# Stick-breaking attention: softplus-and-sum weights replaced by sigmoids and a running product, with new hand-offs between engines

A Trainium2 kernel in raw Bass, reviewed for correctness before it was run.

## The reference

~~~python
import math
import jax, jax.numpy as jnp
from jax import lax
import numpy as np
D_MODEL = 1024
BATCH = 1
SEQ = 1024
DEPTH = 1
DEC_BATCH = 1
DEC_SEQ = 64
PAST_LEN = 2048
CHUNK = 64
Q_BLOCK = 128
MIX_WIDTH = D_MODEL
DIFF_WIDTH = MIX_WIDTH // 2
SB_WIDTH = MIX_WIDTH - DIFF_WIDTH
DIFF_HEADS = 4
DIFF_QK_DIM = 64
DIFF_V_DIM = DIFF_WIDTH // DIFF_HEADS
DIFF_QK_WIDTH = DIFF_HEADS * 2 * DIFF_QK_DIM
SB_HEADS = 8
SB_HEAD_DIM = SB_WIDTH // SB_HEADS
IN_WIDTH = 2 * DIFF_QK_WIDTH + DIFF_WIDTH + 3 * SB_WIDTH
D_FF = -(-8 * D_MODEL // (3 * 256)) * 256
RMS_EPS = 1e-6
NEG_INF = -1e30
kernel_name = 'hymba_diff_stickbreak_stream_step'
def _rms_norm(x, g):
    xf = x.astype(jnp.float32)
    y = xf * lax.rsqrt(jnp.mean(xf * xf, axis=-1, keepdims=True) + RMS_EPS)
    return (y * g.astype(jnp.float32)).astype(x.dtype)
def _alibi_slopes():
    return jnp.exp2(-8.0 / DIFF_HEADS * jnp.arange(1, DIFF_HEADS + 1, dtype=jnp.float32))
def _lambda_init(layer):
    return 0.8 - 0.6 * math.exp(-0.3 * layer)
def _project(n, w_in):
    B, T, _ = n.shape
    qkv = n @ w_in.astype(n.dtype)
    o1 = DIFF_QK_WIDTH
    o2 = o1 + DIFF_QK_WIDTH
    o3 = o2 + DIFF_WIDTH
    o4 = o3 + SB_WIDTH
    o5 = o4 + SB_WIDTH
    qd = qkv[..., :o1].reshape(B, T, DIFF_HEADS, 2 * DIFF_QK_DIM)
    kd = qkv[..., o1:o2].reshape(B, T, DIFF_HEADS, 2 * DIFF_QK_DIM)
    vd = qkv[..., o2:o3].reshape(B, T, DIFF_HEADS, DIFF_V_DIM)
    qs = qkv[..., o3:o4].reshape(B, T, SB_HEADS, SB_HEAD_DIM)
    ks = qkv[..., o4:o5].reshape(B, T, SB_HEADS, SB_HEAD_DIM)
    vs = qkv[..., o5:].reshape(B, T, SB_HEADS, SB_HEAD_DIM)
    return qd, kd, vd, qs, ks, vs
def _diff_attention(q, k, v, q_pos, k_pos, lam, lam_init, subln_g):
    B, Tq = q.shape[0], q.shape[1]
    Tk = k.shape[1]
    qf = q.astype(jnp.float32).reshape(B, Tq, DIFF_HEADS, 2, DIFF_QK_DIM)
    kf = k.astype(jnp.float32).reshape(B, Tk, DIFF_HEADS, 2, DIFF_QK_DIM)
    s = jnp.einsum('bqhmd,bkhmd->bhmqk', qf, kf) * (DIFF_QK_DIM ** -0.5)
    dist = jnp.abs(q_pos[:, None] - k_pos[None, :]).astype(jnp.float32)
    bias = -_alibi_slopes()[:, None, None] * dist
    visible = (k_pos[None, :] // CHUNK) <= (q_pos[:, None] // CHUNK)
    s = jnp.where(visible, s + bias[None, :, None], NEG_INF)
    p = jax.nn.softmax(s, axis=-1)
    a = p[:, :, 0] - lam * p[:, :, 1]
    o = jnp.einsum('bhqk,bkhd->bqhd', a, v.astype(jnp.float32))
    o = o * lax.rsqrt(jnp.mean(o * o, axis=-1, keepdims=True) + RMS_EPS)
    o = o * subln_g.astype(jnp.float32) * (1.0 - lam_init)
    return o.reshape(B, Tq, DIFF_WIDTH)
def _stick_breaking(q, k, v, q_pos, k_pos):
    B, Tq = q.shape[0], q.shape[1]
    z = jnp.einsum('bqhd,bkhd->bhqk', q.astype(jnp.float32), k.astype(jnp.float32)) * (SB_HEAD_DIM ** -0.5)
    causal = k_pos[None, :] < q_pos[:, None]
    log_keep = jnp.where(causal, jax.nn.log_sigmoid(-z), 0.0)
    after = lax.cumsum(log_keep, axis=3, reverse=True) - log_keep
    a = jnp.where(causal, jnp.exp(jax.nn.log_sigmoid(z) + after), 0.0)
    o = jnp.einsum('bhqk,bkhd->bqhd', a, v.astype(jnp.float32))
    return o.reshape(B, Tq, SB_WIDTH)
def _swiglu(h, g, w_gate, w_up, w_down):
    n = _rms_norm(h, g)
    dt = n.dtype
    return (jax.nn.silu(n @ w_gate.astype(dt)) * (n @ w_up.astype(dt))) @ w_down.astype(dt)
def setup_inputs(seed: int = 0) -> dict:
    key = jax.random.key(seed)
    ks = jax.random.split(key, 20)
    f32 = jnp.float32
    nrm = lambda k, shape, scale: jax.random.normal(k, shape, f32) * scale
    return {
        'x_prompt': nrm(ks[0], (BATCH, SEQ, D_MODEL), 1.0),
        'x_sample': nrm(ks[1], (DEC_BATCH, DEC_SEQ, D_MODEL), 1.0),
        'cache_diff_k': nrm(ks[2], (DEPTH, DEC_BATCH, PAST_LEN, DIFF_HEADS, 2 * DIFF_QK_DIM), 1.0),
        'cache_diff_v': nrm(ks[3], (DEPTH, DEC_BATCH, PAST_LEN, DIFF_HEADS, DIFF_V_DIM), 1.0),
        'cache_sb_k': nrm(ks[4], (DEPTH, DEC_BATCH, PAST_LEN, SB_HEADS, SB_HEAD_DIM), 1.0),
        'cache_sb_v': nrm(ks[5], (DEPTH, DEC_BATCH, PAST_LEN, SB_HEADS, SB_HEAD_DIM), 1.0),
        'norm_attn_g': 1.0 + nrm(ks[6], (DEPTH, D_MODEL), 0.02),
        'w_in': nrm(ks[7], (DEPTH, D_MODEL, IN_WIDTH), D_MODEL ** -0.5),
        'lambda_q1': nrm(ks[8], (DEPTH, DIFF_QK_DIM), 0.1),
        'lambda_k1': nrm(ks[9], (DEPTH, DIFF_QK_DIM), 0.1),
        'lambda_q2': nrm(ks[10], (DEPTH, DIFF_QK_DIM), 0.1),
        'lambda_k2': nrm(ks[11], (DEPTH, DIFF_QK_DIM), 0.1),
        'diff_subln_g': 1.0 + nrm(ks[12], (DEPTH, DIFF_V_DIM), 0.02),
        'w_out': nrm(ks[13], (DEPTH, MIX_WIDTH, D_MODEL), MIX_WIDTH ** -0.5),
        'norm_ffn_g': 1.0 + nrm(ks[14], (DEPTH, D_MODEL), 0.02),
        'w_gate': nrm(ks[15], (DEPTH, D_MODEL, D_FF), D_MODEL ** -0.5),
        'w_up': nrm(ks[16], (DEPTH, D_MODEL, D_FF), D_MODEL ** -0.5),
        'w_down': nrm(ks[17], (DEPTH, D_FF, D_MODEL), D_FF ** -0.5),
        'norm_final_g': 1.0 + nrm(ks[18], (D_MODEL,), 0.02),
    }
def reference(x_prompt, x_sample, cache_diff_k, cache_diff_v, cache_sb_k, cache_sb_v,
              norm_attn_g, w_in, lambda_q1, lambda_k1, lambda_q2, lambda_k2, diff_subln_g,
              w_out, norm_ffn_g, w_gate, w_up, w_down, norm_final_g):
    xp = x_prompt
    xs = x_sample
    pos_prompt = jnp.arange(SEQ, dtype=jnp.int32)
    dec_seq = x_sample.shape[1]
    pos_sample_q = PAST_LEN + jnp.arange(dec_seq, dtype=jnp.int32)
    pos_sample_k = jnp.arange(PAST_LEN + dec_seq, dtype=jnp.int32)
    p_dk, p_dv, p_sk, p_sv = [], [], [], []
    s_dk, s_dv, s_sk, s_sv = [], [], [], []
    for l in range(DEPTH):
        lam_init = _lambda_init(l)
        lam = (jnp.exp(jnp.sum(lambda_q1[l].astype(jnp.float32) * lambda_k1[l].astype(jnp.float32)))
               - jnp.exp(jnp.sum(lambda_q2[l].astype(jnp.float32) * lambda_k2[l].astype(jnp.float32)))
               + lam_init)
        n = _rms_norm(xp, norm_attn_g[l])
        qd, kd, vd, qs, ks_, vs = _project(n, w_in[l])
        def prompt_block(b):
            start = b * Q_BLOCK
            qpos = start + jnp.arange(Q_BLOCK, dtype=jnp.int32)
            qd_b = lax.dynamic_slice_in_dim(qd, start, Q_BLOCK, axis=1)
            qs_b = lax.dynamic_slice_in_dim(qs, start, Q_BLOCK, axis=1)
            od = _diff_attention(qd_b, kd, vd, qpos, pos_prompt, lam, lam_init, diff_subln_g[l])
            osb = _stick_breaking(qs_b, ks_, vs, qpos, pos_prompt)
            return jnp.concatenate([od, osb], axis=-1)
        blocks = lax.map(prompt_block, jnp.arange(SEQ // Q_BLOCK, dtype=jnp.int32))
        mixed = jnp.transpose(blocks, (1, 0, 2, 3)).reshape(xp.shape[0], SEQ, MIX_WIDTH).astype(xp.dtype)
        hp = xp + mixed @ w_out[l].astype(xp.dtype)
        xp = hp + _swiglu(hp, norm_ffn_g[l], w_gate[l], w_up[l], w_down[l])
        p_dk.append(kd); p_dv.append(vd); p_sk.append(ks_); p_sv.append(vs)
        n = _rms_norm(xs, norm_attn_g[l])
        qd2, kd2, vd2, qs2, ks2, vs2 = _project(n, w_in[l])
        kd_all = jnp.concatenate([cache_diff_k[l].astype(kd2.dtype), kd2], axis=1)
        vd_all = jnp.concatenate([cache_diff_v[l].astype(vd2.dtype), vd2], axis=1)
        ks_all = jnp.concatenate([cache_sb_k[l].astype(ks2.dtype), ks2], axis=1)
        vs_all = jnp.concatenate([cache_sb_v[l].astype(vs2.dtype), vs2], axis=1)
        od = _diff_attention(qd2, kd_all, vd_all, pos_sample_q, pos_sample_k, lam, lam_init, diff_subln_g[l])
        osb = _stick_breaking(qs2, ks_all, vs_all, pos_sample_q, pos_sample_k)
        mixed_s = jnp.concatenate([od, osb], axis=-1).astype(xs.dtype)
        hs = xs + mixed_s @ w_out[l].astype(xs.dtype)
        xs = hs + _swiglu(hs, norm_ffn_g[l], w_gate[l], w_up[l], w_down[l])
        s_dk.append(kd2); s_dv.append(vd2); s_sk.append(ks2); s_sv.append(vs2)
    y_prompt = _rms_norm(xp, norm_final_g)
    y_sample = _rms_norm(xs, norm_final_g)
    prompt_diff_k = jnp.stack(p_dk)
    prompt_diff_v = jnp.stack(p_dv)
    prompt_sb_k = jnp.stack(p_sk)
    prompt_sb_v = jnp.stack(p_sv)
    sample_diff_k = jnp.stack(s_dk)
    sample_diff_v = jnp.stack(s_dv)
    sample_sb_k = jnp.stack(s_sk)
    sample_sb_v = jnp.stack(s_sv)
    return (y_prompt, y_sample, prompt_diff_k, prompt_diff_v, prompt_sb_k, prompt_sb_v,
            sample_diff_k, sample_diff_v, sample_sb_k, sample_sb_v)
_drawn_inputs = setup_inputs
def setup_inputs(seed=0):
    import zlib
    import numpy as np
    out = dict(_drawn_inputs(seed))
    spreads = {}
    factors = {'norm_attn_g': 2.734,
     'lambda_k1': 8.0,
     'lambda_q2': 8.0,
     'diff_subln_g': 6.046,
     'norm_ffn_g': 4.566,
     'norm_final_g': 8.402,
     'cache_diff_k': 8.0,
     'cache_diff_v': 8.0}
    for name, (base, spread) in spreads.items():
        noise = np.random.default_rng([zlib.crc32(name.encode()), seed]).standard_normal(out[name].shape)
        drawn = base * np.exp(spread * noise) if base else spread * noise
        out[name] = __import__('jax').numpy.asarray(drawn.astype(out[name].dtype))
    for name, factor in factors.items():
        out[name] = (out[name] * factor).astype(out[name].dtype)
    return out
~~~

## The kernel before

This version passed the check below.

Parts that the change does not touch are left out, as marked.

~~~python
import math
from contextlib import ExitStack
import concourse.bass as bass
from concourse import mybir
F32 = mybir.dt.float32
F32R = mybir.dt.float32r
ALU = mybir.AluOpType
ACT = mybir.ActivationFunctionType
AX = mybir.AxisListType
P = 128
CHUNK = 64
EPS = 1e-6
NEG_INF = -1e30
LAM_INIT = 0.8 - 0.6 * math.exp(-0.3 * 0)
BANK = 512
SOFTPLUS_LINEAR = 40.0
def token_tiles(seq, dec):
    return [(i * P, P) for i in range(seq // P)] + [(seq, dec)]
def split_rows(tiles, prompt, sample, i):
    t0, n = tiles[i]
    return prompt[t0:t0 + n, :] if i < len(tiles) - 1 else sample[0:n, :]
def norm_rows_act(nc, act, src, junk, sumsq, done, count):
    if count:
        act.wait_ge(done, count)
    nc.scalar.activation(junk, src, ACT.Square, accum_out=sumsq).then_inc(done, 1)
def rstd_pool(nc, pool, ms, sumsq, rstd, neg_half, width, done, count):
    nc.gpsimd.tensor_scalar(ms, sumsq, 1.0 / width, EPS, ALU.mult, ALU.add).then_inc(done, 1)
    pool.wait_ge(done, 2 * count + 1)
    nc.gpsimd.tensor_tensor(rstd, ms, neg_half, ALU.pow).then_inc(done, 1)
def project(nc, t):
    tiles = token_tiles(t["seq"], t["dec"])
    NT, T = len(tiles), t["seq"] + t["dec"]
    D = t["x_prompt"].shape[1]
    KD = D // P
    NG = t["w_in"].shape[1] // BANK
    w_in = t["w_in"].rearrange("(k p) n -> p k n", p=P)
    with ExitStack() as ctx:
        def sbuf(name, shape, dtype=F32):
            return ctx.enter_context(nc.sbuf_tensor(name, shape, dtype))
        def psum(name, shape):
            return ctx.enter_context(nc.psum_tensor(name, shape, F32))
        def sem(name):
            return ctx.enter_context(nc.semaphore(name))
# ... lines 44 to 100 left out
        def _(pool):
            def split_w(g):
                for k in range(0, KD, 1 if g else 2):
# ... lines 104 to 106 left out
                    nc.gpsimd.tensor_tensor(w_lo[g % 2][:, k], w_raw[:, g % 2, k],
                                            w_hi[g % 2][:, k].bitcast(F32), ALU.subtract).then_inc(w_lo_done, 1)
            for i in range(NT):
                n = tiles[i][1]
# ... lines 111 to 118 left out
        def _(act):
# ... lines 120 to 129 left out
            def evacuate(m):
                n = tiles[m % NT][1]
                act.wait_ge(projected, m + 1)
                if m >= 4:
                    act.wait_ge(stored[m % 4], 16 * (m // 4))
                nc.scalar.copy(out_sb[0:n, m % 4], ps_proj[0:n, m % 4]).then_inc(evacuated, 1)
                if m >= 1:
                    store(m - 1)
            square(0)
            for i in range(NT):
# ... lines 140 to 142 left out
                for j in range(2):
                    q = 2 * i + j
                    act.wait_ge(turned, q + 1)
                    nc.scalar.copy(nT_hi[:, 4 * j:4 * j + 4, t0:t0 + n], ps_turn[:, q % 4, :, 0:n]).then_inc(n_hi, 1)
                if i == 0:
                    square(1)
# ... lines 149 to 156 left out
        def _(dve):
# ... lines 158 to 163 left out
            def norm(i):
# ... lines 165 to 170 left out
                nc.vector.scalar_tensor_tensor(xn[0:n, i % 2], x_sb[0:n, i % 3], rstd[0:n, i:i + 1], g_sb[0:n],
                                               ALU.mult, ALU.mult).then_inc(normed, 1)
            def split_n(i):
                t0, n = tiles[i]
                for j in range(2):
                    q = 2 * i + j
                    dve.wait_ge(n_hi, q + 1)
                    nc.vector.tensor_tensor(nT_lo[:, 4 * j:4 * j + 4, t0:t0 + n], ps_turn[:, q % 4, :, 0:n],
                                            nT_hi[:, 4 * j:4 * j + 4, t0:t0 + n].bitcast(F32),
                                            ALU.subtract).then_inc(n_lo, 1)
            norm(0)
            for half in range(2):
# ... lines 183 to 241 left out
def attend(nc, t):
    seq, dec, past = t["seq"], t["dec"], t["past"]
    NC = seq // CHUNK + 1
    NU, ND = 8, 4
    LIVE = past + dec
    NTASK = NU * NC
    SB0 = ND * NC
    VT = seq // P + -(-LIVE // P)
    QSCALE = 64 ** -0.5
    WIDE = 256
    MASK0 = WIDE - CHUNK
    RAW, TURNED, STATS = 6, 5, 4
    DISTANCES, TABLES = 2, 11
    def keys(s):
        c = s % NC
        return CHUNK * (c + 1) if c < NC - 1 else LIVE
    def blocks(s):
        return [(b, min(P, keys(s) - b)) for b in range(0, keys(s), P)]
    def segments(s):
        n = keys(s)
        ends = list(range(BANK, n, BANK)) + [n]
# ... lines 263 to 269 left out
    PP = 4 * P
# ... lines 271 to 277 left out
    NP = len(pieces)
# ... lines 279 to 283 left out
    PROMPT = 3 * seq // PP
# ... lines 285 to 292 left out
    KD = t["w_out"].shape[0] // P
# ... lines 294 to 302 left out
    Z_WIDTH, W_WIDTH = z_slots[4] + seq, LIVE + seq
# ... lines 304 to 321 left out
    with ExitStack() as ctx:
        def sbuf(name, shape, dtype=F32):
            return ctx.enter_context(nc.sbuf_tensor(name, shape, dtype))
        def psum(name, shape):
            return ctx.enter_context(nc.psum_tensor(name, shape, F32))
        def sem(name):
            return ctx.enter_context(nc.semaphore(name))
        KW, VW, QW = seq + LIVE, VT * 2 * P, NC * P
# ... lines 330 to 365 left out
        mask_ready = sem("mask_ready")
        bias_done = sem("bias_done")
        prep_turned = sem("prep_turned")
        prep_hi = sem("prep_hi")
        prep_lo = sem("prep_lo")
        v_hi = sem("v_hi")
        v_lo = sem("v_lo")
        scored = sem("scored")
        biased = sem("biased")
        copied = sem("copied")
        max_step = sem("max_step")
        max_ready = sem("max_ready")
        clamped = sem("clamped")
        exp_done = sem("exp_done")
        kept = sem("kept")
        summed = sem("summed")
        exponents = sem("exponents")
        low_exponents = sem("low_exponents")
        weights = sem("weights")
        inv_done = sem("inv_done")
        a_turned = sem("a_turned")
        a_hi = sem("a_hi")
        a_lo = sem("a_lo")
        a_used = sem("a_used")
        o_half = sem("o_half")
        o_done = sem("o_done")
        o_stored = [sem(f"o_stored{i}") for i in range(4)]
        block = ctx.enter_context(nc.Block())
        def summed_before(s):
            return 2 * (s - SB0) + 2 * (s // NC - ND)
        def cut(s):
            return keys(s) // 2 if s % NC == NC - 1 else 0
        def is_diff(s):
            return s < SB0
        def is_sb(s):
            return SB0 <= s < NTASK
        def z(s, a=0, n=None):
            n = keys(s) - a if n is None else n
            return z_arena[:, z_at[s] + a:z_at[s] + a + n]
        def w(s, a=0, n=None):
            n = keys(s) - a if n is None else n
            return w_arena[:, w_at[s] + a:w_at[s] + a + n]
        def stat(tile, s):
            return tile[:, s % STATS:s % STATS + 1]
        steps = range(min(pieces_in), NTASK + 2)
        @block.sync
        def _(sp):
# ... lines 413 to 464 left out
            for i in range(4):
                sp.wait_ge(o_stored[i], 32 * len(range(i, NTASK, 4)))
        @block.gpsimd
        def _(pool):
            for a in (0, CHUNK):
                if a:
                    pool.wait_ge(tables, 1)
                nc.gpsimd.iota(w_arena[a:a + CHUNK, 0:LIVE], [[-1, LIVE]], base=past, channel_multiplier=1,
                               allow_small_or_imprecise_dtypes=True).then_inc(tables, 1)
            def make_tables():
                made = DISTANCES
                for q in (qT_hi[1], qT_lo[1]):
                    for a in (0, CHUNK):
                        off = q[a:a + CHUNK, :, CHUNK - a:P - a].bitcast(mybir.dt.uint32)
                        pool.wait_ge(tables, made)
                        nc.gpsimd.memset(off, 0).then_inc(tables, 1)
                        made += 1
                pool.wait_ge(tables, made)
                nc.gpsimd.memset(mask, 0.0).then_inc(tables, 1)
                made += 1
                pool.wait_ge(tables, made)
                nc.gpsimd.memset(mask_r[:].bitcast(mybir.dt.uint32), 0).then_inc(tables, 1)
                made += 1
                for a in (0, CHUNK):
                    pool.wait_ge(tables, made)
                    nc.gpsimd.affine_select(out=mask[a:a + CHUNK], in_=mask[a:a + CHUNK], compare_op=ALU.is_gt,
                                            fill=NEG_INF, base=0, pattern=[[-1, CHUNK]],
                                            channel_multiplier=1).then_inc(tables, 1)
                    made += 1
                pool.wait_ge(tables, made)
                nc.gpsimd.tensor_copy(ident_r[:], t["ident"][:]).then_inc(tables, 1)
                made += 1
                assert made == TABLES
                pool.wait_ge(tables, made)
                nc.gpsimd.tensor_copy(mask_r[:, MASK0:MASK0 + CHUNK], mask).then_inc(mask_ready, 1)
            def split_values(n):
                u, j = divmod(n, NP)
# ... lines 502 to 504 left out
                nc.gpsimd.tensor_tensor(v[u % 2][0:m, place:place + k, 1, :], raw[0:m, n % RAW, 0:k],
                                        v[u % 2][0:m, place:place + k, 0, :].bitcast(F32),
                                        ALU.subtract).then_inc(v_lo, 1)
            def split_w_out(i):
                k, j = divmod(i, 2)
                part = (slice(None), k, slice(j * BANK, (j + 1) * BANK))
                pool.wait_ge(wo_hi_done, i + 1)
                nc.gpsimd.tensor_tensor(t["wo_lo"][part], raw[:, (WO0 + i) % RAW].rearrange("p a b -> p (a b)"),
                                        t["wo_hi"][part].bitcast(F32), ALU.subtract).then_inc(wo_lo_done, 1)
            def exponent(s):
                pool.wait_ge(summed, summed_before(s) + 2)
                nc.gpsimd.tensor_tensor(z(s, cut(s)), z(s, cut(s)), w(s, cut(s)), ALU.subtract) \
                    .then_inc(exponents, 1)
            def maximum(s):
                nb = len(segments(s))
                pool.wait_ge(biased, seg0[s + 1])
                if s >= STATS:
                    pool.wait_ge(weights, s - STATS + 1)
                sm = seg_max[:, s % STATS]
                for b in range(1, nb - 1):
                    nc.gpsimd.tensor_scalar(sm[:, b:b + 1], sm[:, b:b + 1], sm[:, b - 1:b], None,
                                            ALU.max).then_inc(max_step, 1)
                    pool.wait_ge(max_step, (nb - 2) * (s // NC) + b)
                last = sm[:, nb - 1:nb]
                if nb > 1:
                    nc.gpsimd.tensor_scalar(stat(neg_max, s), last, sm[:, nb - 2:nb - 1], -1.0, ALU.max,
                                            ALU.mult).then_inc(max_ready, 1)
                else:
                    nc.gpsimd.tensor_scalar(stat(neg_max, s), last, -1.0, None, ALU.mult).then_inc(max_ready, 1)
            pool.wait_ge(tables, DISTANCES)
            for s in steps:
                if s == 0:
                    pool.wait_ge(max_ready, 3)
                    make_tables()
                    pool.wait_ge(mask_ready, 1)
                for n in pieces_in.get(s, ()):
                    if n in value_order:
                        split_values(n)
                    elif n >= WO0:
                        split_w_out(n - WO0)
                if is_sb(s + 2):
                    exponent(s + 2)
                if 0 <= s + 3 and is_diff(s + 3):
                    maximum(s + 3)
        @block.scalar
        def _(act):
            nc.scalar.preload_act_table_set("natural_log_exp_and_others")
            def prepare(n):
                u, j = divmod(n, NP)
                kind, _, _, rows, place = pieces[j]
                k, m = max(1, rows // P), min(P, rows)
                if u == 1:
                    act.wait_ge(tables, TABLES)
                if u >= 2:
                    act.wait_ge(a_used, grp0[NC * (u - 1)])
                if kind == "v":
                    act.wait_ge(raw_loaded[n % RAW], 16 * (n // RAW + 1))
                    nc.scalar.copy(v[u % 2][0:m, place:place + k, 0, :], raw[0:m, n % RAW, 0:k]).then_inc(v_hi, 1)
                    return
                e = turn_order[n]
                act.wait_ge(prep_turned, e + 1)
                src = ps_prep[:, e % 2].rearrange("p a b -> p (a b)")
                if kind == "k":
                    nc.scalar.copy(kT_hi[u % 2][:, place:place + rows], src[:, 0:rows]).then_inc(prep_hi, 1)
                else:
                    ch = rows // CHUNK
                    srcq = src[:, 0:rows].rearrange("p (c q) -> p c q", q=CHUNK)
                    for a in (0, CHUNK):
                        last = nc.scalar.activation(qT_hi[u % 2][a:a + CHUNK, place:place + ch, a:a + CHUNK],
                                                    srcq[a:a + CHUNK], ACT.Copy, scale=QSCALE)
                    last.then_inc(prep_hi, 1)
            def copy_scores(s):
                if z_over[s] >= 0:
                    act.wait_ge(a_turned, grp0[z_over[s] + 1])
                for b, (a, n) in enumerate(segments(s)):
                    e = seg0[s] + b
                    act.wait_ge(scored, e + 1)
                    nc.scalar.copy(z(s, a, n), ps_z[:, e % 2, 0:n]).then_inc(copied, 1)
            def begin(s):
                if is_diff(s):
                    act.wait_ge(max_ready, s + 1)
                    if s >= STATS:
                        act.wait_ge(inv_done, s - STATS + 1)
                    nc.scalar.activation(z(s), z(s), ACT.Exp, bias=stat(neg_max, s),
                                         accum_out=stat(row_sum, s)).then_inc(weights, 1)
                else:
                    act.wait_ge(clamped, s - SB0 + 1)
                    nc.scalar.activation(w(s), w(s), ACT.Exp).then_inc(exp_done, 1)
                    act.wait_ge(exp_done, s - SB0 + 1)
                    nc.scalar.activation(w(s), w(s), ACT.Ln, bias=1.0).then_inc(kept, 1)
            def finish(s):
                act.wait_ge(exponents, s - SB0 + 1)
                if cut(s):
                    nc.scalar.activation(z(s, cut(s)), z(s, cut(s)), ACT.Exp)
                    act.wait_ge(low_exponents, s // NC - ND + 1)
                    nc.scalar.activation(z(s, 0, cut(s)), z(s, 0, cut(s)), ACT.Exp).then_inc(weights, 1)
                else:
                    nc.scalar.activation(z(s), z(s), ACT.Exp).then_inc(weights, 1)
            def split(s):
                for g, bl in enumerate(groups(s)):
                    e = grp0[s] + g
                    act.wait_ge(a_turned, e + 1)
                    if e >= TURNED:
                        act.wait_ge(a_used, e - TURNED + 1)
                    f = sum(m == P for _, m in bl)
                    if f:
                        last = nc.scalar.copy(aT_hi[:, e % TURNED, 0:f], ps_aT[:, e % 2, 0:f])
# ... lines 612 to 615 left out
            def left(s):
                act.wait_ge(a_used, grp0[s + 1])
                if s >= 4:
                    act.wait_ge(o_stored[s % 4], 32 * (s // 4))
                act.wait_ge(inv_done, s + 1)
                nc.scalar.activation(o_sb[:, s % 4], ps_o[:, s % 2, 0:P], ACT.Copy,
                                     scale=stat(inv_sum, s)).then_inc(o_half, 1)
            act.wait_ge(zeroed, 4)
            for s in steps:
                for n in pieces_in.get(s, ()):
                    if n < WO0:
                        prepare(n)
                if s == 2:
                    act.wait_ge(lam_dve, 2)
                    nc.scalar.activation(lam[:, 2:4], lam[:, 0:2], ACT.Exp).then_inc(lam_act, 1)
                if 0 <= s + 2 < NTASK:
                    begin(s + 2)
                if 0 <= s < NTASK:
                    split(s)
                if is_sb(s + 3):
                    copy_scores(s + 3)
                if is_sb(s + 1):
                    finish(s + 1)
                if 0 <= s - 2 and is_diff(s - 2):
                    left(s - 2)
        @block.vector
        def _(dve):
            def prepare(n):
                u, j = divmod(n, NP)
                kind, _, _, rows, place = pieces[j]
                e = turn_order[n]
                dve.wait_ge(prep_hi, e + 1)
                src = ps_prep[:, e % 2].rearrange("p a b -> p (a b)")
                if kind == "k":
                    nc.vector.tensor_tensor(kT_lo[u % 2][:, place:place + rows], src[:, 0:rows],
                                            kT_hi[u % 2][:, place:place + rows].bitcast(F32),
                                            ALU.subtract).then_inc(prep_lo, 1)
                else:
                    ch = rows // CHUNK
                    srcq = src[:, 0:rows].rearrange("p (c q) -> p c q", q=CHUNK)
                    for a in (0, CHUNK):
                        part = (slice(a, a + CHUNK), slice(place, place + ch), slice(a, a + CHUNK))
                        last = nc.vector.scalar_tensor_tensor(qT_lo[u % 2][part], srcq[a:a + CHUNK], QSCALE,
                                                              qT_hi[u % 2][part].bitcast(F32), ALU.mult,
                                                              ALU.subtract)
                    last.then_inc(prep_lo, 1)
            def sum_softplus(s):
                q = summed_before(s)
                dve.wait_ge(kept, s - SB0 + 1)
                later = 0.0
                for a, n in ((cut(s), None), (0, cut(s)))[:2 if cut(s) else 1]:
                    nc.vector.tensor_tensor(w(s, a, n), z(s, a, n), w(s, a, n), ALU.max).then_inc(summed, 1)
                    q += 1
                    dve.wait_ge(summed, q)
                    back = w(s, a, n)[:, ::-1]
                    nc.vector.tensor_tensor_scan(back, back, back, later, ALU.add, ALU.bypass).then_inc(summed, 1)
                    q += 1
                    later = w(s, a, 1)
                if cut(s):
                    dve.wait_ge(summed, q)
                    nc.vector.tensor_tensor(z(s, 0, cut(s)), z(s, 0, cut(s)), w(s, 0, cut(s)),
                                            ALU.subtract).then_inc(low_exponents, 1)
            def read_scores(s):
                n = keys(s)
                if is_diff(s):
                    if s % NC == 0:
                        u = s // NC
                        if u == 0:
                            dve.wait_ge(tables, DISTANCES)
                            nc.vector.scalar_tensor_tensor(bias, bias, -1.0, bias,
                                                           ALU.mult, ALU.min).then_inc(bias_done, 1)
                            dve.wait_ge(bias_done, 1)
                        else:
                            dve.wait_ge(biased, seg0[s])
                        nc.vector.tensor_scalar(bias, bias, 0.25, None, ALU.mult).then_inc(bias_done, 1)
                        dve.wait_ge(bias_done, u + 2)
                    if z_over[s] >= 0:
                        dve.wait_ge(a_turned, grp0[z_over[s] + 1])
                    if s >= STATS:
                        dve.wait_ge(max_ready, s - STATS + 1)
                    for b, (a, m) in enumerate(segments(s)):
                        e = seg0[s] + b
                        dve.wait_ge(scored, e + 1)
                        off = LIVE - n + a
                        nc.vector.tensor_tensor_reduce(z(s, a, m), ps_z[:, e % 2, 0:m], bias[:, off:off + m],
                                                       1.0, -3e38, ALU.add, ALU.max,
                                                       seg_max[:, s % STATS, b:b + 1]).then_inc(biased, 1)
                else:
                    dve.wait_ge(copied, seg0[s + 1] - seg0[SB0])
                    if w_over[s] >= SB0:
                        dve.wait_ge(exponents, w_over[s] - SB0 + 1)
                        if w_over[s] // NC > ND:
                            dve.wait_ge(low_exponents, w_over[s] // NC - ND)
                    else:
                        dve.wait_ge(biased, seg0[SB0])
                    nc.vector.tensor_scalar(w(s), z(s), SOFTPLUS_LINEAR, None, ALU.min).then_inc(clamped, 1)
            def split(s):
                for g, bl in enumerate(groups(s)):
                    e = grp0[s] + g
                    dve.wait_ge(a_hi, e + 1)
                    f = sum(m == P for _, m in bl)
                    if f:
                        last = nc.vector.tensor_tensor(aT_lo[:, e % TURNED, 0:f], ps_aT[:, e % 2, 0:f],
                                                       aT_hi[:, e % TURNED, 0:f].bitcast(F32), ALU.subtract)
                    if f < len(bl):
# ... lines 721 to 724 left out
                if is_diff(s):
                    dve.wait_ge(weights, s + 1)
                    nc.vector.reciprocal(stat(inv_sum, s), stat(row_sum, s)).then_inc(inv_done, 1)
            def output(s):
                o, half = o_sb[:, s % 4], ps_o[:, s % 2, P:2 * P]
                if is_diff(s):
                    dve.wait_ge(o_half, s + 1)
                    nc.vector.scalar_tensor_tensor(o, half, stat(inv_sum, s), o, ALU.mult,
                                                   ALU.add).then_inc(o_done, 1)
                else:
                    dve.wait_ge(a_used, grp0[s + 1])
                    dve.wait_ge(o_stored[s % 4], 32 * (s // 4))
                    halves = ps_o[:, s % 2, 0:2 * P].rearrange("p (a n) -> p n a", a=2)
                    nc.vector.tensor_reduce(o, halves, AX.X, ALU.add).then_inc(o_done, 1)
            def split_w_out(i):
                k, j = divmod(i, 2)
                n = WO0 + i
                dve.wait_ge(raw_loaded[n % RAW], 16 * (n // RAW + 1))
                if i == 0:
                    dve.wait_ge(a_used, grp0[NC * (NU - 1)])
                nc.vector.tensor_copy(t["wo_hi"][:, k, j * BANK:(j + 1) * BANK],
                                      raw[:, n % RAW].rearrange("p a b -> p (a b)")).then_inc(wo_hi_done, 1)
            def lambda_products():
                dve.wait_ge(small_loaded, 64)
                for j in range(2):
                    nc.vector.tensor_tensor_reduce(lam_prod[:, j], lambdas[:, 2 * j], lambdas[:, 2 * j + 1], 1.0,
                                                   0.0, ALU.mult, ALU.add, lam[:, j:j + 1]).then_inc(lam_dve, 1)
            def negative_lambda():
                dve.wait_ge(lam_act, 1)
                nc.vector.tensor_tensor(lam[:, 4:5], lam[:, 3:4], lam[:, 2:3], ALU.subtract).then_inc(lam_dve, 1)
                dve.wait_ge(lam_dve, 3)
                nc.vector.tensor_scalar(lam[:, 5:6], lam[:, 4:5], -LAM_INIT, None, ALU.add).then_inc(lam_dve, 1)
            for q in (qT_hi[0], qT_lo[0]):
                for a in (0, CHUNK):
                    off = q[a:a + CHUNK, :, CHUNK - a:P - a].bitcast(mybir.dt.uint32)
                    nc.vector.memset(off, 0).then_inc(zeroed, 1)
            for s in steps:
                for n in pieces_in.get(s, ()):
# ... lines 763 to 767 left out
                    lambda_products()
                if s == 3:
                    negative_lambda()
                if 0 <= s + 3 and is_diff(s + 3):
                    read_scores(s + 3)
                if 0 <= s < NTASK:
                    split(s)
                if 0 <= s - 2:
                    output(s - 2)
                if is_sb(s + 3):
                    read_scores(s + 3)
                if is_sb(s + 2):
                    sum_softplus(s + 2)
        @block.tensor
        def _(pe):
            def prepare(n):
                rows = pieces[n % NP][3]
                e = turn_order[n]
                pe.wait_ge(raw_loaded[n % RAW], 16 * (n // RAW + 1))
                if e >= 2:
                    pe.wait_ge(prep_lo, e - 1)
                for i in range(max(1, rows // P)):
# ... lines 790 to 797 left out
            def score(s, first, last):
# ... lines 799 to 801 left out
                if s == SB0 and first == 0:
                    pe.wait_ge(mask_ready, 1)
                q_hi, q_lo = qT_hi[u % 2][:, c], qT_lo[u % 2][:, c]
                for b, (a, n) in list(enumerate(segments(s)))[first:last]:
                    e = seg0[s] + b
                    if e >= 2:
                        if e - 2 < seg0[SB0]:
                            pe.wait_ge(biased, e - 1)
                        else:
                            pe.wait_ge(copied, e - 1 - seg0[SB0])
                    m = max(n, WIDE)
                    out = ps_z[:, e % 2, 0:m]
                    k0 = key_base(s) + a
                    k_hi, k_lo = kT_hi[u % 2][:, k0:k0 + m], kT_lo[u % 2][:, k0:k0 + m]
                    nc.tensor.matmul(out, q_hi, k_hi, start=True, stop=False)
                    nc.tensor.matmul(out, q_hi, k_lo, start=False, stop=False)
                    if is_sb(s) and a + n == keys(s):
                        at = m - n
                        nc.tensor.matmul(out[:, m - WIDE:m], ident_r[:], mask_r[:, at:at + WIDE], start=False,
                                         stop=False)
                    nc.tensor.matmul(out, q_lo, k_hi, start=False, stop=True).then_inc(scored, 1)
            def turn(s, g):
                e = grp0[s] + g
                if g == 0:
                    pe.wait_ge(weights, s + 1)
                if e >= 2:
                    pe.wait_ge(a_lo, e - 1)
                for i, (b, m) in enumerate(groups(s)[g]):
                    last = nc.tensor.transpose(ps_aT[0:m, e % 2, i], z(s, b, m), t["ident"][:, :])
                last.then_inc(a_turned, 1)
            def values(s, g):
                u = s // NC
                e = grp0[s] + g
                pe.wait_ge(a_lo, e + 1)
                if g == 0 and pieces_end(s):
# ... lines 837 to 859 left out
def mix(nc, t, h_all, nT_hi, nT_lo):
    tiles = token_tiles(t["seq"], t["dec"])
    NT = len(tiles)
    D = t["x_prompt"].shape[1]
    KD = D // P
    DW = t["mixed1"].shape[1]
    NH = DW // P
    wo_hi, wo_lo = t["wo_hi"], t["wo_lo"]
    lam = t["lam"]
    with ExitStack() as ctx:
        def sbuf(name, shape, dtype=F32):
            return ctx.enter_context(nc.sbuf_tensor(name, shape, dtype))
        def psum(name, shape):
            return ctx.enter_context(nc.psum_tensor(name, shape, F32))
        def sem(name):
            return ctx.enter_context(nc.semaphore(name))
# ... lines 876 to 943 left out
        def _(act):
            def split_m(i):
                n = tiles[i][1]
                for j in range(2):
                    act.wait_ge(turned, 2 * i + j + 1)
                    if i >= 2:
                        act.wait_ge(multiplied, 2 * (i - 1))
                    nc.scalar.copy(mT_hi[:, i % 2, 4 * j:4 * j + 4, 0:n], ps_m[:, j, :, 0:n]).then_inc(m_hi, 1)
            split_m(0)
            for i in range(NT + 1):
                if i + 1 < NT:
                    split_m(i + 1)
                if i >= 1:
# ... lines 957 to 960 left out
                    nc.scalar.activation(xn[0:n], h_all[0:n, i - 1], ACT.Square,
                                         accum_out=sumsq[0:n, i - 1:i]).then_inc(squared, 1)
                    for j in range(2):
                        act.wait_ge(n_turned, 2 * (i - 1) + j + 1)
                        nc.scalar.copy(nT_hi[:, 4 * j:4 * j + 4, t0:t0 + n], ps_n[:, j, :, 0:n]).then_inc(n_hi, 1)
        @block.vector
        def _(dve):
            def combine(i):
# ... lines 969 to 973 left out
                nc.vector.scalar_tensor_tensor(d, m1[0:n, i % 2], lam[0:n, 5:6], d, ALU.mult,
                                               ALU.add).then_inc(combined, 1)
                dve.wait_ge(combined, 6 * i + 1)
                nc.vector.tensor_tensor(squares, d, d, ALU.mult).then_inc(combined, 1)
                dve.wait_ge(combined, 6 * i + 2)
                nc.vector.tensor_reduce(head_sq[0:n, i], squares.rearrange("p (h v) -> p h v", h=NH),
                                        AX.X, ALU.add).then_inc(combined, 1)
                if i == 0:
                    dve.wait_ge(subln_loaded, 16)
                    nc.vector.tensor_scalar(subln[:], subln[:], 1.0 - LAM_INIT, None,
                                            ALU.mult).then_inc(subln_scaled, 1)
                    dve.wait_ge(subln_scaled, 1)
                nc.vector.tensor_tensor(dh, dh, subln[0:n].unsqueeze(1).to_broadcast([n, NH, P]),
                                        ALU.mult).then_inc(combined, 1)
                dve.wait_ge(combined, 6 * i + 4)
                dve.wait_ge(head_rstd_done, 2 * (i + 1))
                nc.vector.tensor_tensor(dh, dh, head_rstd[0:n, i].unsqueeze(2).to_broadcast([n, NH, P]),
                                        ALU.mult).then_inc(combined, 2)
            def split_m(i):
                n = tiles[i][1]
                for j in range(2):
                    dve.wait_ge(m_hi, 2 * i + j + 1)
                    nc.vector.tensor_tensor(mT_lo[:, i % 2, 4 * j:4 * j + 4, 0:n], ps_m[:, j, :, 0:n],
                                            mT_hi[:, i % 2, 4 * j:4 * j + 4, 0:n].bitcast(F32),
                                            ALU.subtract).then_inc(m_lo, 1)
            def add(i):
                n = tiles[i][1]
# ... lines 1001 to 1084 left out
def feed(nc, t, h_all, nT_hi, nT_lo):
    tiles = token_tiles(t["seq"], t["dec"])
    NT, T = len(tiles), t["seq"] + t["dec"]
    D = h_all.shape[2]
    KD = D // P
    NF = t["w_gate"].shape[1] // P
# ... lines 1091 to 1093 left out
    G = NF // 2
    HALF = KD // 2
    NY = 2 * NT
    with ExitStack() as ctx:
        def sbuf(name, shape, dtype=F32):
            return ctx.enter_context(nc.sbuf_tensor(name, shape, dtype))
        def psum(name, shape):
            return ctx.enter_context(nc.psum_tensor(name, shape, F32))
        def sem(name):
            return ctx.enter_context(nc.semaphore(name))
        GU, WD = 2 * D, 3 * D
# ... lines 1105 to 1142 left out
        C = len(chunks)
# ... lines 1144 to 1307 left out
def encoder_step(nc, t):
    D = t["x_prompt"].shape[1]
    tiles = token_tiles(t["seq"], t["dec"])
    T = t["seq"] + t["dec"]
    with (
        nc.sbuf_tensor("ident", [P, P], F32) as ident,
        nc.sbuf_tensor("neg_half", [P, 4], F32) as neg_half,
        nc.sbuf_tensor("lam", [P, 8], F32) as lam,
        nc.sbuf_tensor("staging", [P, 3 * D], F32) as staging,
        nc.sbuf_tensor("shared", [P, 2 * D * D // P], F32R) as shared,
        nc.semaphore("m_loaded0") as m_loaded0,
        nc.semaphore("m_loaded1") as m_loaded1,
        nc.semaphore("gu_loaded") as gu_loaded,
        nc.semaphore("wd_loaded") as wd_loaded,
    ):
# ... lines 1323 to 1332 left out
        with nc.semaphore("cleared") as cleared, nc.Block() as block:
# ... lines 1334 to 1343 left out
        with (
            nc.sbuf_tensor("h_all", [P, len(tiles), D], F32) as h_all,
            nc.sbuf_tensor("n2T_hi", [P, D // P, T], F32R) as nT_hi,
            nc.sbuf_tensor("n2T_lo", [P, D // P, T], F32R) as nT_lo,
# ... lines 1348 to 1350 left out
_INS = ['x_prompt', 'x_sample', 'cache_diff_k', 'cache_diff_v', 'cache_sb_k', 'cache_sb_v', 'norm_attn_g', 'w_in',
        'lambda_q1', 'lambda_k1', 'lambda_q2', 'lambda_k2', 'diff_subln_g', 'w_out', 'norm_ffn_g', 'w_gate', 'w_up',
        'w_down', 'norm_final_g']
_OUTS = ['y_prompt', 'y_sample', 'prompt_diff_k', 'prompt_diff_v', 'prompt_sb_k', 'prompt_sb_v',
         'sample_diff_k', 'sample_diff_v', 'sample_sb_k', 'sample_sb_v']
def kernel(**inputs):
# ... lines 1357 to 1369 left out
    for name in _INS:
# ... lines 1371 to 1373 left out
        t[name] = nc.dram_tensor(f"in_{name}", a.shape, mybir.dt.from_np(a.dtype), kind="ExternalInput").ap()
    out_shapes = {"y_prompt": (seq, D), "y_sample": (dec, D)}
    for name in _OUTS:
        rows = seq if "prompt" in name else dec
        shape = out_shapes.get(name, (rows, half))
        t[name] = nc.dram_tensor(f"out_{name}", shape, F32, kind="ExternalOutput").ap()
    q_d = nc.dram_tensor("q_diff", (seq + dec, half), F32, kind="Internal").ap()
    q_s = nc.dram_tensor("q_sb", (seq + dec, half), F32, kind="Internal").ap()
    t["mixed"] = nc.dram_tensor("mixed", (seq + dec, D), F32, kind="Internal").ap()
    t["mixed1"] = nc.dram_tensor("mixed1", (seq + dec, half), F32, kind="Internal").ap()
# ... lines 1384 to 1405 left out
~~~

## The change

The stick-breaking half of the attention no longer goes through logarithms. ScalarE reads each score segment from PSUM twice, writing sigmoid(-z) to the `w` arena and sigmoid(z) to the `z` arena. VectorE then forms the reverse running product of the keep factors in place and multiplies it, shifted by one key, into the break factors. This removes the score copy, the clamp, the Exp/Ln/Exp passes, GpSimd's subtraction and the special halving of the long decode rows.

~~~diff
--- before.py
+++ after.py
@@ -12,9 +12,8 @@
 EPS = 1e-6
 NEG_INF = -1e30
 LAM_INIT = 0.8 - 0.6 * math.exp(-0.3 * 0)
 BANK = 512
-SOFTPLUS_LINEAR = 40.0
 def token_tiles(seq, dec):
     return [(i * P, P) for i in range(seq // P)] + [(seq, dec)]
 def split_rows(tiles, prompt, sample, i):
     t0, n = tiles[i]
@@ -371,17 +370,14 @@
         v_hi = sem("v_hi")
         v_lo = sem("v_lo")
         scored = sem("scored")
         biased = sem("biased")
-        copied = sem("copied")
+        kept = sem("kept")
+        broken = sem("broken")
         max_step = sem("max_step")
         max_ready = sem("max_ready")
-        clamped = sem("clamped")
-        exp_done = sem("exp_done")
-        kept = sem("kept")
-        summed = sem("summed")
-        exponents = sem("exponents")
-        low_exponents = sem("low_exponents")
+        survived = sem("survived")
+        sb_weights = sem("sb_weights")
         weights = sem("weights")
         inv_done = sem("inv_done")
         a_turned = sem("a_turned")
         a_hi = sem("a_hi")
@@ -390,12 +386,8 @@
         o_half = sem("o_half")
         o_done = sem("o_done")
         o_stored = [sem(f"o_stored{i}") for i in range(4)]
         block = ctx.enter_context(nc.Block())
-        def summed_before(s):
-            return 2 * (s - SB0) + 2 * (s // NC - ND)
-        def cut(s):
-            return keys(s) // 2 if s % NC == NC - 1 else 0
         def is_diff(s):
             return s < SB0
         def is_sb(s):
             return SB0 <= s < NTASK
@@ -510,12 +502,8 @@
                 part = (slice(None), k, slice(j * BANK, (j + 1) * BANK))
                 pool.wait_ge(wo_hi_done, i + 1)
                 nc.gpsimd.tensor_tensor(t["wo_lo"][part], raw[:, (WO0 + i) % RAW].rearrange("p a b -> p (a b)"),
                                         t["wo_hi"][part].bitcast(F32), ALU.subtract).then_inc(wo_lo_done, 1)
-            def exponent(s):
-                pool.wait_ge(summed, summed_before(s) + 2)
-                nc.gpsimd.tensor_tensor(z(s, cut(s)), z(s, cut(s)), w(s, cut(s)), ALU.subtract) \
-                    .then_inc(exponents, 1)
             def maximum(s):
                 nb = len(segments(s))
                 pool.wait_ge(biased, seg0[s + 1])
                 if s >= STATS:
@@ -541,10 +529,8 @@
                     if n in value_order:
                         split_values(n)
                     elif n >= WO0:
                         split_w_out(n - WO0)
-                if is_sb(s + 2):
-                    exponent(s + 2)
                 if 0 <= s + 3 and is_diff(s + 3):
                     maximum(s + 3)
         @block.scalar
         def _(act):
@@ -572,35 +558,27 @@
                     for a in (0, CHUNK):
                         last = nc.scalar.activation(qT_hi[u % 2][a:a + CHUNK, place:place + ch, a:a + CHUNK],
                                                     srcq[a:a + CHUNK], ACT.Copy, scale=QSCALE)
                     last.then_inc(prep_hi, 1)
-            def copy_scores(s):
+            def gates(s):
                 if z_over[s] >= 0:
                     act.wait_ge(a_turned, grp0[z_over[s] + 1])
+                if w_over[s] >= SB0:
+                    act.wait_ge(sb_weights, w_over[s] - SB0 + 1)
+                else:
+                    act.wait_ge(biased, seg0[SB0])
                 for b, (a, n) in enumerate(segments(s)):
                     e = seg0[s] + b
                     act.wait_ge(scored, e + 1)
-                    nc.scalar.copy(z(s, a, n), ps_z[:, e % 2, 0:n]).then_inc(copied, 1)
+                    nc.scalar.activation(w(s, a, n), ps_z[:, e % 2, 0:n], ACT.Sigmoid,
+                                         scale=-1.0).then_inc(kept, 1)
+                    nc.scalar.activation(z(s, a, n), ps_z[:, e % 2, 0:n], ACT.Sigmoid).then_inc(broken, 1)
             def begin(s):
-                if is_diff(s):
-                    act.wait_ge(max_ready, s + 1)
-                    if s >= STATS:
-                        act.wait_ge(inv_done, s - STATS + 1)
-                    nc.scalar.activation(z(s), z(s), ACT.Exp, bias=stat(neg_max, s),
-                                         accum_out=stat(row_sum, s)).then_inc(weights, 1)
-                else:
-                    act.wait_ge(clamped, s - SB0 + 1)
-                    nc.scalar.activation(w(s), w(s), ACT.Exp).then_inc(exp_done, 1)
-                    act.wait_ge(exp_done, s - SB0 + 1)
-                    nc.scalar.activation(w(s), w(s), ACT.Ln, bias=1.0).then_inc(kept, 1)
-            def finish(s):
-                act.wait_ge(exponents, s - SB0 + 1)
-                if cut(s):
-                    nc.scalar.activation(z(s, cut(s)), z(s, cut(s)), ACT.Exp)
-                    act.wait_ge(low_exponents, s // NC - ND + 1)
-                    nc.scalar.activation(z(s, 0, cut(s)), z(s, 0, cut(s)), ACT.Exp).then_inc(weights, 1)
-                else:
-                    nc.scalar.activation(z(s), z(s), ACT.Exp).then_inc(weights, 1)
+                act.wait_ge(max_ready, s + 1)
+                if s >= STATS:
+                    act.wait_ge(inv_done, s - STATS + 1)
+                nc.scalar.activation(z(s), z(s), ACT.Exp, bias=stat(neg_max, s),
+                                     accum_out=stat(row_sum, s)).then_inc(weights, 1)
             def split(s):
                 for g, bl in enumerate(groups(s)):
                     e = grp0[s] + g
                     act.wait_ge(a_turned, e + 1)
@@ -627,16 +605,14 @@
                         prepare(n)
                 if s == 2:
                     act.wait_ge(lam_dve, 2)
                     nc.scalar.activation(lam[:, 2:4], lam[:, 0:2], ACT.Exp).then_inc(lam_act, 1)
-                if 0 <= s + 2 < NTASK:
+                if 0 <= s + 2 and is_diff(s + 2):
                     begin(s + 2)
                 if 0 <= s < NTASK:
                     split(s)
                 if is_sb(s + 3):
-                    copy_scores(s + 3)
-                if is_sb(s + 1):
-                    finish(s + 1)
+                    gates(s + 3)
                 if 0 <= s - 2 and is_diff(s - 2):
                     left(s - 2)
         @block.vector
         def _(dve):
@@ -658,58 +634,41 @@
                         last = nc.vector.scalar_tensor_tensor(qT_lo[u % 2][part], srcq[a:a + CHUNK], QSCALE,
                                                               qT_hi[u % 2][part].bitcast(F32), ALU.mult,
                                                               ALU.subtract)
                     last.then_inc(prep_lo, 1)
-            def sum_softplus(s):
-                q = summed_before(s)
-                dve.wait_ge(kept, s - SB0 + 1)
-                later = 0.0
-                for a, n in ((cut(s), None), (0, cut(s)))[:2 if cut(s) else 1]:
-                    nc.vector.tensor_tensor(w(s, a, n), z(s, a, n), w(s, a, n), ALU.max).then_inc(summed, 1)
-                    q += 1
-                    dve.wait_ge(summed, q)
-                    back = w(s, a, n)[:, ::-1]
-                    nc.vector.tensor_tensor_scan(back, back, back, later, ALU.add, ALU.bypass).then_inc(summed, 1)
-                    q += 1
-                    later = w(s, a, 1)
-                if cut(s):
-                    dve.wait_ge(summed, q)
-                    nc.vector.tensor_tensor(z(s, 0, cut(s)), z(s, 0, cut(s)), w(s, 0, cut(s)),
-                                            ALU.subtract).then_inc(low_exponents, 1)
+            def survive(s):
+                n = keys(s)
+                dve.wait_ge(kept, seg0[s + 1] - seg0[SB0])
+                back = w(s)[:, ::-1]
+                nc.vector.tensor_tensor_scan(back, back, back, 1.0, ALU.mult, ALU.bypass).then_inc(survived, 1)
+                dve.wait_ge(survived, s - SB0 + 1)
+                dve.wait_ge(broken, seg0[s + 1] - seg0[SB0])
+                nc.vector.tensor_tensor(z(s, 0, n - 1), z(s, 0, n - 1), w(s, 1, n - 1),
+                                        ALU.mult).then_inc(sb_weights, 1)
             def read_scores(s):
                 n = keys(s)
-                if is_diff(s):
-                    if s % NC == 0:
-                        u = s // NC
-                        if u == 0:
-                            dve.wait_ge(tables, DISTANCES)
-                            nc.vector.scalar_tensor_tensor(bias, bias, -1.0, bias,
-                                                           ALU.mult, ALU.min).then_inc(bias_done, 1)
-                            dve.wait_ge(bias_done, 1)
-                        else:
-                            dve.wait_ge(biased, seg0[s])
-                        nc.vector.tensor_scalar(bias, bias, 0.25, None, ALU.mult).then_inc(bias_done, 1)
-                        dve.wait_ge(bias_done, u + 2)
-                    if z_over[s] >= 0:
-                        dve.wait_ge(a_turned, grp0[z_over[s] + 1])
-                    if s >= STATS:
-                        dve.wait_ge(max_ready, s - STATS + 1)
-                    for b, (a, m) in enumerate(segments(s)):
-                        e = seg0[s] + b
-                        dve.wait_ge(scored, e + 1)
-                        off = LIVE - n + a
-                        nc.vector.tensor_tensor_reduce(z(s, a, m), ps_z[:, e % 2, 0:m], bias[:, off:off + m],
-                                                       1.0, -3e38, ALU.add, ALU.max,
-                                                       seg_max[:, s % STATS, b:b + 1]).then_inc(biased, 1)
-                else:
-                    dve.wait_ge(copied, seg0[s + 1] - seg0[SB0])
-                    if w_over[s] >= SB0:
-                        dve.wait_ge(exponents, w_over[s] - SB0 + 1)
-                        if w_over[s] // NC > ND:
-                            dve.wait_ge(low_exponents, w_over[s] // NC - ND)
+                if s % NC == 0:
+                    u = s // NC
+                    if u == 0:
+                        dve.wait_ge(tables, DISTANCES)
+                        nc.vector.scalar_tensor_tensor(bias, bias, -1.0, bias,
+                                                       ALU.mult, ALU.min).then_inc(bias_done, 1)
+                        dve.wait_ge(bias_done, 1)
                     else:
-                        dve.wait_ge(biased, seg0[SB0])
-                    nc.vector.tensor_scalar(w(s), z(s), SOFTPLUS_LINEAR, None, ALU.min).then_inc(clamped, 1)
+                        dve.wait_ge(biased, seg0[s])
+                    nc.vector.tensor_scalar(bias, bias, 0.25, None, ALU.mult).then_inc(bias_done, 1)
+                    dve.wait_ge(bias_done, u + 2)
+                if z_over[s] >= 0:
+                    dve.wait_ge(a_turned, grp0[z_over[s] + 1])
+                if s >= STATS:
+                    dve.wait_ge(max_ready, s - STATS + 1)
+                for b, (a, m) in enumerate(segments(s)):
+                    e = seg0[s] + b
+                    dve.wait_ge(scored, e + 1)
+                    off = LIVE - n + a
+                    nc.vector.tensor_tensor_reduce(z(s, a, m), ps_z[:, e % 2, 0:m], bias[:, off:off + m],
+                                                   1.0, -3e38, ALU.add, ALU.max,
+                                                   seg_max[:, s % STATS, b:b + 1]).then_inc(biased, 1)
             def split(s):
                 for g, bl in enumerate(groups(s)):
                     e = grp0[s] + g
                     dve.wait_ge(a_hi, e + 1)
@@ -773,12 +732,10 @@
                 if 0 <= s < NTASK:
                     split(s)
                 if 0 <= s - 2:
                     output(s - 2)
-                if is_sb(s + 3):
-                    read_scores(s + 3)
                 if is_sb(s + 2):
-                    sum_softplus(s + 2)
+                    survive(s + 2)
         @block.tensor
         def _(pe):
             def prepare(n):
                 rows = pieces[n % NP][3]
@@ -807,9 +764,9 @@
                     if e >= 2:
                         if e - 2 < seg0[SB0]:
                             pe.wait_ge(biased, e - 1)
                         else:
-                            pe.wait_ge(copied, e - 1 - seg0[SB0])
+                            pe.wait_ge(broken, e - 1 - seg0[SB0])
                     m = max(n, WIDE)
                     out = ps_z[:, e % 2, 0:m]
                     k0 = key_base(s) + a
                     k_hi, k_lo = kT_hi[u % 2][:, k0:k0 + m], kT_lo[u % 2][:, k0:k0 + m]
@@ -821,10 +778,12 @@
                                          stop=False)
                     nc.tensor.matmul(out, q_lo, k_hi, start=False, stop=True).then_inc(scored, 1)
             def turn(s, g):
                 e = grp0[s] + g
-                if g == 0:
+                if g == 0 and is_diff(s):
                     pe.wait_ge(weights, s + 1)
+                elif g == 0:
+                    pe.wait_ge(sb_weights, s - SB0 + 1)
                 if e >= 2:
                     pe.wait_ge(a_lo, e - 1)
                 for i, (b, m) in enumerate(groups(s)[g]):
                     last = nc.tensor.transpose(ps_aT[0:m, e % 2, i], z(s, b, m), t["ident"][:, :])
~~~

## The check

The check is the build for the chip, then a run in the instruction-level simulator with its race detector on. The run must end, and the outputs must be finite and agree with the reference within bounds. The ways it can end:

A. it passes
B. a data race: two accesses to the same memory (SBUF, PSUM or DRAM) that nothing orders, a PSUM bank conflict among them
C. a semaphore race: a wait that different increments can meet, or an increment or clear that is not ordered with a wait and can change what the wait sees
D. deadlock or hang: instructions wait on each other for ever, whether the build finds the cycle, the simulator stops, or the run times out
E. NaN or inf turns up in an output or on the way
F. wrong values: finite, but they differ from the reference by more than the check allows
G. a read of memory that was never written or still holds another tile's data, or an access out of bounds
H. the build refuses the kernel: no space, an operand or instruction that the hardware rules do not allow, or a check of the builder such as low-precision accumulation
I. the chip stops the program with an error

## The review, before the run

**Algebra.** The weight of key j is sigmoid(z_j) times the product of sigmoid(-z_k) over k > j.
- The scan runs over `w(s)[:, ::-1]` with initial 1.0 and `ALU.mult, ALU.bypass`. The passing version used the same form with `ALU.add`, so column j becomes the product over k >= j.
- `z(s, 0, n - 1) * w(s, 1, n - 1)` takes the product from j+1. Column n-1 keeps its sigmoid, and its empty product is 1.
- Masked scores are -1e30, giving keep 1 and break 0. That is the reference's `where`.

**Score banks.** PE writes `ps_z[:, e % 2]` and ScalarE reads it twice.
- PE waits `broken, e - 1 - seg0[SB0]`, which is exactly the count after segment e-2.
- The `kept` read of that bank comes earlier on the same in-order engine. The old code already relied on this: the first Exp in `finish` and the first half in `prepare` carry no increment.
- At the boundary, `e - 2 < seg0[SB0]` still waits on `biased`.

**`w` arena.** ScalarE is now the first writer.
- It waits `sb_weights, w_over[s] - SB0 + 1`. VectorE raises this at the last read of the old occupant.
- The first stick-breaking task has no such occupant and waits `biased, seg0[SB0]`, the last read of the distance table. ScalarE's program order carries that to every later task.

**`z` arena.** The `a_turned` wait on `z_over` is unchanged. `survive` waits for all of the task's `broken` increments before multiplying in place. PE's `turn` waits on `sb_weights`, which also covers the untouched last column transitively.

**Counts.**
- `kept` and `broken` rise once per segment, so `seg0[s + 1] - seg0[SB0]` is exact.
- `survived` and `sb_weights` rise once per task.
- `weights` now counts difference tasks only. Its shown waits are in `maximum`, in `split` under `is_diff`, and in `turn` under `is_diff`. Each waits at an index below SB0.
- The wait between scan and multiply covers VectorE's same-engine read after write.

**Deadlock, the least trusted place.** `gates(s + 3)` at ScalarE step s now waits for a VectorE product.
- In the old VectorE order, `read_scores(s + 3)` stood before `sum_softplus(s + 2)` and waited on the exponents of `w_over[s + 3]`. Because that ran, `w_over[s + 3] <= s + 1`.
- The new wait therefore needs `survive(s + 1)` at VectorE step s-1. That needs `gates(s + 1)` from ScalarE step s-2, and `split(s - 1)` and `left(s - 3)` from step s-1, all already issued.
- Old ScalarE step s also waited, through `clamped(s + 2)`, for VectorE step s-1 beyond `output(s - 3)`. The coupling to PE is no tighter.
- With w_over = s+2 there would have been a cycle through `o_half` at the boundary. The old ordering excludes it.

**GpSimd.** Without `exponent` it can run ahead. The low half of w_out still waits on `wo_hi_done`, which follows `a_used`. The wait lines of `split_values` are hidden but unchanged.

**Initialisation and shapes.** All columns of `w(s)` are written segment by segment before the scan, and all columns of `z(s)` before the multiply. The decode scan covers 2112 columns in one instruction. Its operands share start partitions.

**Tables.** The preload names an exp/ln set, and Sigmoid sits in another. The Trainium skill, "ScalarE: Activation LUTs", says a compiler pass loads the needed set before each activation. The last difference Exp, `begin(SB0 - 1)`, precedes `gates(SB0)`, so this phase switches once.

**Numerics.** Rounding in the product grows at worst by about 2112 × 6e-8, or 1.3e-4 relative, and typically far less. Underflow goes to zero, as in the reference. A naive sigmoid that divides exp by 1 + exp could give NaN at ±1e30. A reciprocal form gives 0 and 1.

The remaining doubts are the hidden slot arithmetic, the PE loop and the simulator's Sigmoid.

Chances: A 87%, B 3%, C 1%, D 3%, E 1.5%, F 2.5%, G 0.5%, H 1%, I 0.5%.

Forecast: A

## The result

The version passed the check. It also gave the right result on a Trainium2 chip.

## Why

The simulator run with the race detector on passed, and so did a run on a chip. These lines account for it.

**Two readers of one score bank.** ScalarE reads each segment in `ps_z[:, e % 2, 0:n]` twice, raising `kept` after the first read and `broken` after the second. PE reuses the bank after `pe.wait_ge(broken, e - 1 - seg0[SB0])`, which is the count once segment e-2 has been read the second time. The first read came earlier on the same engine. A wait on `kept` with the same number would free the bank between the two reads, and the matmul could meet the second sigmoid (not run).

**The `w` arena.** For each stick-breaking task its first writer is now ScalarE instead of VectorE. `act.wait_ge(sb_weights, w_over[s] - SB0 + 1)` waits for the product that last reads the old occupant. The first stick-breaking task waits `biased, seg0[SB0]`, after which the distance table is no longer read. Without these waits a sigmoid could overwrite factors still being multiplied (not run).

**The product in place.** VectorE waits for all of the task's `kept`, scans, and waits `survived, s - SB0 + 1`. It then waits for all of the task's `broken` and multiplies. The middle wait matters although both instructions are on one engine: the Trainium skill, "VectorE: DVE Perf Modes", says that the drain after each VectorE operation does not make a same-engine read after write safe.

**The count that shrank.** There are 17 tasks for each of the 4 difference heads, so SB0 is 68. `weights` now stops at 68. `turn` therefore chooses by kind: `weights, s + 1` for difference tasks, `sb_weights, s - SB0 + 1` for the others. Left as it was, the first stick-breaking task would wait for 69, which nothing raises (not run). The other printed waits on `weights` are reached by difference tasks only.

**Progress.** In code order, ScalarE step s runs `split(s)` and then `gates(s + 3)`. VectorE step s-1 runs `split(s - 1)`, `output(s - 3)` and then `survive(s + 1)`.
- In the version before, `read_scores(s + 3)` came ahead of `sum_softplus(s + 2)` on VectorE and waited on the old occupant's `exponents`. That version ended, so a stick-breaking occupant of that space is at latest task s+1.
- The new wait in `gates(s + 3)` therefore needs at most `survive(s + 1)`. What that needs from ScalarE comes from steps s-2 and s-1.
- An occupant at s+2 would have had no such slack.

**The values.** The reversed scan starts at 1.0, so column j holds the product from j to the end. `z(s, 0, n - 1)` times `w(s, 1, n - 1)` shifts by one key, as the reference's `after` does. The last column is left unmultiplied. Its empty product is 1, and under the strict `k_pos < q_pos` mask its break factor is zero for every query. Multiplying without the shift would apply each key's own keep factor to it (not run). A mask of -1e30 gives keep 1 and break 0, both finite.

**Not settled.** The slot tables `z_over` and `w_over`, PE's main loop and some waits in GpSimd's value split are not printed. The error margin is not reported. No variant with one of these lines removed was run.

## On a chip

A simulator pass leaves open whether the chip's Sigmoid table is the active one, since the kernel preloads an exp/ln set. The skill pages on ScalarE say that a function missing from the active set gives wrong results without a fault, that a compiler pass loads the set it needs, and that the sigmoid fit is allowed 40 ULP. The reported chip run gave the right result, which settles that for the inputs it used.

## The review in hindsight

The forecast was right. The step that decided it was the deadlock argument. It read the order of the version that had passed, "`read_scores(s + 3)` stood before `sum_softplus(s + 2)`", and drew "`w_over[s + 3] <= s + 1`" from it. That bounded a slot table whose code is not printed and closed the new cross-engine wait that the review trusted least. The counts of `broken` against bank reuse, and of `weights` against its remaining waiters, closed most of the rest.

One real flaw lies in the numerics. "Rounding in the product grows at worst by about 2112 × 6e-8" counts only the multiplications. Each factor can also carry the error of the sigmoid itself. With the skill page's 40 ULP budget, about 2.4e-6 near 1, a one-sided error over 2112 factors could reach about 5e-3. That is far above the review's 1.3e-4, and the review left it out. The runs passed, so it did not matter here, but the estimate was not a worst case.

The review also called the last column's product empty without noting that its break factor is zero for every query, a second reason why it may be skipped.

## What to carry to other kernels

When a rewrite gives a buffer a new first writer or a bank a second reader, check that the release comes after every access, and that its number is exact at the boundary between the old and new kinds of work. When a semaphore stops being raised for some tasks, look up every wait on it and make sure none asks for more than the new total. A passing earlier version can bound hidden tables that the change leaves alone: values that would have deadlocked its order are ruled out. In a long product, count the error of each factor as well as the rounding of each multiplication.
